# A change to a kernel

A Trainium2 kernel in Tile. Each change is traced through the code before it is run; then its result is given, and at the end why.

## The inputs

From the reference program:

~~~python
D_MODEL = 1024
BATCH = 1
SEQ = 512
DEPTH = 1
ATTN_HEADS = 8
ATTN_KV_HEADS = 2
ATTN_GROUP = ATTN_HEADS // ATTN_KV_HEADS
HEAD_DIM = 64
WINDOW = 128
BLOCK = 128
NUM_BUCKETS = 32
MAX_DISTANCE = 128
GLA_HEADS = 4
GLA_KEY_DIM = D_MODEL // 2
GLA_VAL_DIM = D_MODEL
GLA_HEAD_K = GLA_KEY_DIM // GLA_HEADS
GLA_HEAD_V = GLA_VAL_DIM // GLA_HEADS
GLA_GATE_RANK = 16
GLA_GATE_TAU = 16.0
GLA_CHUNK = 64
D_FF = -(-8 * D_MODEL // (3 * 256)) * 256
PLE_DIM = 256
EPS = 1e-6
SPLITS = (ATTN_HEADS * HEAD_DIM, ATTN_KV_HEADS * HEAD_DIM, ATTN_KV_HEADS * HEAD_DIM,
          GLA_KEY_DIM, GLA_KEY_DIM, GLA_VAL_DIM, GLA_GATE_RANK, GLA_VAL_DIM,
          D_MODEL, D_MODEL)
D_IN = (ATTN_HEADS * HEAD_DIM + 2 * ATTN_KV_HEADS * HEAD_DIM + 2 * GLA_KEY_DIM
        + 2 * GLA_VAL_DIM + GLA_GATE_RANK + 2 * D_MODEL)
kernel_name = "hybrid_swa_gla_gated_merge"
_first_inputs = setup_inputs
_narrow_inputs = setup_inputs
~~~

The reference program's inputs, by name, type and shape:

~~~text
x: float32 [1, 512, 1024]
p: float32 [1, 1, 512, 256]
w_in: float32 [1, 1024, 5904]
w_gk2: float32 [1, 16, 512]
b_gk: float32 [1, 512]
sinks: float32 [1, 8]
rel_table: float32 [32, 8]
w_proj_attn: float32 [1, 512, 1024]
w_proj_gla: float32 [1, 1024, 1024]
gla_norm: float32 [1, 256]
w_out: float32 [1, 1024, 1024]
norm_mix: float32 [1, 1024]
norm_ffn: float32 [1, 1024]
w_ffn_in: float32 [1, 1024, 5632]
w_ffn_out: float32 [1, 2816, 1024]
norm_ple: float32 [1, 1024]
w_ple_gate: float32 [1, 1024, 1024]
w_ple: float32 [1, 256, 1024]
norm_final: float32 [1024]
~~~

## The kernel

This version passes the check below. Parts that the changes do not touch are left out, as marked.

~~~python
from contextlib import ExitStack, nullcontext
from itertools import chain
import concourse.bass as bass
import concourse.tile as tile
from concourse import mybir
from concourse.masks import make_identity
from concourse._compat import with_exitstack
F32 = mybir.dt.float32
F32R = mybir.dt.float32r
U8 = mybir.dt.uint8
AF = mybir.ActivationFunctionType
ALU = mybir.AluOpType
AX = mybir.AxisListType
P = 128
S = 512
D = 1024
NT = S // P
KD = D // P
EPS = 1e-6
# ... lines 20 to 22 left out
C_QA, C_KA, C_VA = 0, 512, 640
# ... lines 24 to 53 left out
):
# ... lines 55 to 61 left out
    norm_mix, norm_ffn, norm_ple = norm_mix[0], norm_ffn[0], norm_ple[0]
    cpool = ctx.enter_context(tc.tile_pool(name="cpool", bufs=1))
    big = ctx.enter_context(tc.tile_pool(name="big", bufs=16))
    wp = ctx.enter_context(tc.tile_pool(name="wp", bufs=4))
    tp = ctx.enter_context(tc.tile_pool(name="tp", bufs=8))
    sm = ctx.enter_context(tc.tile_pool(name="sm", bufs=4))
    psum = ctx.enter_context(tc.tile_pool(name="psum", bufs=8, space=bass.MemoryType.PSUM))
    dram = ctx.enter_context(tc.tile_pool(name="dram", bufs=1, space=bass.MemoryType.DRAM))
    ALL = slice(None)
    def tok(t):
        return slice(t * P, (t + 1) * P)
    def a8(name, shape=(P, 4, S), dt=F32):
        return big.tile(list(shape), dt, tag="a8", name=name)
    def t2(name, shape=(P, 512), dt=F32):
        return tp.tile(list(shape), dt, tag="t2", name=name)
    def bank(name):
        return psum.tile([P, 512], F32, tag="ps", name=name)
    class Split:
        def __init__(self, name, n=KD):
            self.hi = [a8(f"{name}_h{i}", dt=F32R) for i in range(-(-n // 4))]
            self.lo = [a8(f"{name}_l{i}", dt=F32R) for i in range(-(-n // 4))]
        def part(self, i, *at):
            return self.hi[i][(ALL,) + at], self.lo[i][(ALL,) + at]
        def rows(self, k):
            return self.part(k // 4, k % 4, ALL)
        def tile(self, k, t):
            return self.part(k // 4, k % 4, tok(t))
    def split(dst, src, scale=None, eng=nc.vector):
        hi, lo = dst
        if scale is None:
            nc.scalar.copy(hi, src)
            eng.tensor_tensor(out=lo, in0=src, in1=hi.bitcast(F32), op=ALU.subtract)
        else:
            nc.scalar.activation(hi, src, AF.Copy, scale=scale)
            nc.vector.scalar_tensor_tensor(
                out=lo, in0=src, scalar=scale, in1=hi.bitcast(F32), op0=ALU.mult, op1=ALU.subtract
            )
    def mm3(ps, l, r, first, last):
        nc.tensor.matmul(ps, lhsT=l[0], rhs=r[0], start=first, stop=False)
        nc.tensor.matmul(ps, lhsT=l[0], rhs=r[1], start=False, stop=False)
        nc.tensor.matmul(ps, lhsT=l[1], rhs=r[0], start=False, stop=last)
# ... lines 103 to 108 left out
    wfo = w_ffn_out.rearrange("(k p) c -> p k c", p=P)
    wpgt = w_ple_gate.rearrange("(k p) c -> p k c", p=P)
    units = []
    def u_cols(name, mat, c0):
        for kh in range(2):
            units.append((f"{name}{kh}", (4, 256), [((ALL,), mat[:, 4 * kh : 4 * kh + 4, c0 : c0 + 256])]))
    def u_quad(name, mat, c0):
        units.append((name, None, [[((ALL,), mat[:, 4 * kh : 4 * kh + 4, c0 : c0 + 256])] for kh in range(2)]))
    def u_tok_quads(name, mat, c0):
        for u in range(4):
            units.append((f"{name}{u}", "toks", [mat.rearrange("p (two k) c -> p k two c", two=2)[:, u, :, c0 : c0 + 512]]))
    def u_row_quads(name, mat, k0, n, c0):
        for u in range(n // 2):
            units.append((f"{name}{u}", "rows", [mat[:, k0 + 2 * u : k0 + 2 * u + 2, c0 : c0 + 512]]))
    def u_rows(name, mat, k0, n, c0, ncol=512, per=2):
        for u in range(n // per):
            k = k0 + per * u
            units.append((f"{name}{u}", (per, ncol), [((ALL,), mat[:, k : k + per, c0 : c0 + ncol])]))
    for u in range(4):
        ks = slice(2 * u, 2 * u + 2)
        units.append(
            (
                f"v0{u}",
                (2, 400),
                [
                    ((ALL, ALL, slice(0, 128)), wk[:, ks, C_VA : C_VA + 128]),
                    ((ALL, ALL, slice(128, 400)), wk[:, ks, C_VG + 768 : C_VG + 1040]),
# ... lines 136 to 138 left out
    u_rows("v2", wk, 0, KD, C_VG + 512, 256, 4)
    units.append(("ka", (KD, 128), [((ALL,), wk[:, :, C_KA : C_KA + 128])]))
    u_tok_quads("v1", wk, C_VG)
    for i in range(2):
        halves = []
        for kh in range(2):
            halves.append([])
            for e in range(2):
                for g in range(2):
                    c0 = C_QA + (4 * g + 2 * i + e) * 64
                    dst = (ALL, ALL, slice(128 * e + 64 * g, 128 * e + 64 * g + 64))
                    halves[-1].append((dst, wk[:, 4 * kh : 4 * kh + 4, c0 : c0 + 64]))
        units.append((f"qa{i}", None, halves))
# ... lines 152 to 155 left out
    for i in range(4):
        u_cols(f"ga{i}", wk, C_GA + 256 * i)
        units.append(
            (
                f"pa{i}",
                (4, 256),
                [((slice(64 * g, 64 * g + 64),), wpa[g][:, :, 256 * i : 256 * i + 256]) for g in range(2)],
            )
        )
    for i in range(4):
        u_quad(f"gg{i}", wk, C_GG + 256 * i)
    for i in range(4):
        units.append((f"pg{i}", None, [[((ALL,), wpg[:, kh, :, 256 * i : 256 * i + 256])] for kh in range(2)]))
    for i in range(2):
        u_rows(f"wo{i}", wo, 0, KD, 512 * i)
    for i in range(2):
        u_rows(f"pl{i}", wpl, 0, 2, 512 * i)
    FFN = ((0, 8), (8, 8), (16, 6))
    for gi, (f0, nf) in enumerate(FFN):
        for i in range(nf // 2):
# ... lines 176 to 185 stand in the diff
        def __init__(self):
            self.raw, self.sums, self.ready = [], {}, []
            self.pos = 0
            self.after = None
            self.loads, self.parts = [], []
            for name, shape, pieces in units:
                first = len(self.loads)
                if shape is None:
                    self.loads += [(f"{name}r{kh}", (4, 256), src) for kh, src in enumerate(pieces)]
                    self.parts += [(f"{name}.{j}", ("cols", j), first) for j in range(4)]
                elif shape in ("rows", "toks"):
                    self.loads.append((f"{name}r", (2, 512), [((ALL,), pieces[0])]))
                    self.parts += [(f"{name}.{j}", (shape, j), first) for j in range(2)]
                else:
                    self.loads.append((f"{name}r", shape, pieces))
                    self.parts.append((name, ("all", 0), first))
        def load_to(self, i):
            while len(self.raw) <= min(i, len(self.loads) - 1):
                name, (kt, ncol), pieces = self.loads[len(self.raw)]
                t = wp.tile([P, kt, ncol], F32, tag="raw", name=name, bufs=self.RAW)
                for dst, src in pieces:
                    self.dma = nc.sync.dma_start(t[dst], src)
                self.raw.append(t)
        def sums_to(self, i):
            for name, (kind, j), r in self.parts[: i + 1]:
                if kind == "all" or j or r in self.sums:
                    continue
                def sub(out, a, b, op=ALU.subtract):
                    with tc.issue_after(self.after) if self.after else nullcontext():
                        nc.gpsimd.tensor_tensor(out=out, in0=a, in1=b, op=op)
                if kind == "cols":
                    self.load_to(r + 1)
                    w0, w1 = self.raw[r : r + 2]
                    a11, a21, a12, a22 = w0[:, :, 0:P], w0[:, :, P:], w1[:, :, 0:P], w1[:, :, P:]
                    self.sums[r] = st = [wp.tile([P, 2, 4, P], F32, tag="ws", name=f"{name}s{i}", bufs=2) for i in range(2)]
                    sub(st[0][:, 0], a21, a22, ALU.add)
                    sub(st[0][:, 1], st[0][:, 0], a11)
                    sub(st[1][:, 0], a12, st[0][:, 1])
                    sub(st[1][:, 1], a11, a21)
# ... lines 225 to 230 stand in the diff
                        sub(st[0][:, 0], a21, a22, ALU.add)
                        sub(st[0][:, 1], st[0][:, 0], a11)
                        sub(st[1][:, 0], a12, st[0][:, 1])
                        sub(st[1][:, 1], a11, a21)
                        continue
# ... lines 236 to 241 stand in the diff
                name, (kind, j), r = self.parts[n]
                self.load_to(r + 1 if kind == "cols" else r)
# ... lines 244 to 250 stand in the diff
                    if j == 0 and kind == "toks":
                        split(at(slice(0, 2)), self.raw[r][:, :, 0:256])
                        split(at(2), self.raw[r][:, 1, 256:512])
                    elif j == 0:
                        split(at(0), self.raw[r][:, 0, 0:256])
                        split(at(slice(1, 3)), self.raw[r][:, 1].rearrange("p (a b) -> p a b", a=2))
                    else:
                        for k in range(2):
                            split(at(slice(2 * k, 2 * k + 2)), self.sums[r][k])
                elif j == 0:
                    for kh in range(2):
                        split(at(kh), self.raw[r + kh][:, :, 0:P], eng=nc.gpsimd if kh and name[:2] in self.POOL else nc.vector)
                elif j == 3:
                    split(at(0), self.raw[r + 1][:, :, P:], eng=nc.gpsimd if name[:2] in self.POOL else nc.vector)
                else:
                    self.sums_to(n)
                    split(w, self.sums[r][j - 1])
                self.ready.append(w)
# ... lines 269 to 277 left out
    def aside(dst, src):
        with tc.issue_after(W.dma.ins):
            nc.sync.dma_start(dst, src)
    ident = cpool.tile([P, P], F32, name="ident")
    make_identity(nc, ident)
    ones = cpool.tile([P, 1], F32, name="ones")
    nc.gpsimd.memset(ones, 1.0)
    mhalf = cpool.tile([P, 1], F32, name="mhalf")
    nc.gpsimd.memset(mhalf, -0.5)
    orow = t2("orow", (1, P))
    nc.gpsimd.memset(orow, 1.0)
    junk = cpool.tile([P, 512], mybir.dt.bfloat16, name="junk")
    def gain_tile(dst, g):
        nc.gpsimd.dma_start(dst, g.rearrange("(o d) -> o d", o=1).broadcast_to([P, D]))
        return [(dst, ALL)]
    def rsqrt(a, name):
        r = sm.tile([P, 1], F32, tag="rstd", name=name)
        return r, nc.gpsimd.tensor_tensor(out=r, in0=a, in1=mhalf, op=ALU.pow)
    def mean_eps(ss, n, name, eps=EPS):
        r = sm.tile([P, 1], F32, tag="ms", name=name)
        nc.vector.tensor_scalar(out=r, in0=ss, scalar1=1.0 / n, scalar2=eps, op0=ALU.mult, op1=ALU.add)
        return r
    def add_mean(ss, n, rest, name):
        r = sm.tile([P, 1], F32, tag="ms2", name=name)
        nc.vector.scalar_tensor_tensor(out=r, in0=ss, scalar=1.0 / n, in1=rest, op0=ALU.mult, op1=ALU.add)
        return r
    def norm_a(src, gain, xn, name):
        s2 = sm.tile([P, 2], F32, tag="s2", name=name)
        for i in range(2):
            nc.scalar.activation(junk, src[:, i * 512 : (i + 1) * 512], AF.Square, accum_out=s2[:, i : i + 1])
        m = add_mean(s2[:, 1:2], D, mean_eps(s2[:, 0:1], D, name + "m"), name + "n")
        r, ins = rsqrt(m, name + "r")
        for g, cs in gain:
            nc.vector.scalar_tensor_tensor(out=xn[:, cs], in0=src[:, cs], scalar=r, in1=g, op0=ALU.mult, op1=ALU.mult)
        return ins
    def norm_b(xn, hT, tt, name):
        for half in range(2):
            ps = bank(f"{name}t{half}")
            for j in range(4):
                k = half * 4 + j
                nc.tensor.transpose(out=ps[:, tok(j)], in_=xn[:, tok(k)], identity=ident)
            split(hT.part(half, ALL, tok(tt)), ps.rearrange("p (j t) -> p j t", j=4))
    x0 = [a8(f"x0_{i}", (P, 2, D)) for i in range(2)]
    xn = a8("xn0", (P, 2, D))
    gmix = []
    grow = a8("grow", (1, D))
    nc.sync.dma_start(grow, norm_mix.rearrange("(o d) -> o d", o=1))
    for i in range(2):
        nc.sync.dma_start(x0[0][:, 0, i * 512 : (i + 1) * 512], x[tok(0), i * 512 : (i + 1) * 512])
    W.load_to(1)
    for t in range(1, NT):
        nc.sync.dma_start(x0[t // 2][:, t % 2, :], x[tok(t), :])
    for i in range(2):
        ps = bank(f"gm{i}")
        nc.tensor.matmul(ps, lhsT=orow, rhs=grow[:, i * 512 : (i + 1) * 512], start=True, stop=True)
        gmix.append((ps, slice(i * 512, (i + 1) * 512)))
    class HQuads(Split):
        def sums(self):
            raw = [a8(f"hr{kh}") for kh in range(2)]
            for h in (slice(0, 256), slice(256, 512)):
                for r, hi, lo in zip(raw, self.hi, self.lo):
                    nc.gpsimd.tensor_tensor(
                        out=r[:, :, h], in0=hi[:, :, h].bitcast(F32), in1=lo[:, :, h].bitcast(F32), op=ALU.add
                    )
            sub = lambda o, x, y: nc.vector.tensor_tensor(out=o, in0=x, in1=y, op=ALU.subtract)
            (r11, r12), (r21, r22) = ((r[:, :, 0:256], r[:, :, 256:512]) for r in raw)
            self.t = {x: a8(f"h_{x}", (P, 2, 4, 256), F32R) for x in ("t1", "t2", "t3", "t4")}
            for x, o, a, b in (("t1", r11, r12, r11), ("t3", r12, r22, r12), ("t2", r22, r22, r11), ("t4", r21, r22, r21)):
                sub(o, a, b)
                split((self.t[x][:, 0], self.t[x][:, 1]), o)
        def spill(self):
            self.kept = dram.tile([4, P, 2048], F32, name="h_t")
            for i, t in enumerate(self.t.values()):
                aside(self.kept[i], t.bitcast(F32).rearrange("p a k t -> p (a k t)"))
        def restore(self):
            for i, x in enumerate(self.t):
                t = a8(f"h_{x}b", (P, 2, 4, 256))
                aside(t.rearrange("p a k t -> p (a k t)"), self.kept[i])
                self.t[x] = t.bitcast(F32R)
        def q(self, x):
            if x[0] == "t":
                return self.t[x][:, 0], self.t[x][:, 1]
            return self.part(int(x[1]) - 1, ALL, slice(256 * (int(x[2]) - 1), 256 * int(x[2])))
        def at(self, x, u, ts):
            hi, lo = self.q(x)
            return hi[:, u, ts], lo[:, u, ts]
    hT = HQuads("h")
    kv = a8("kv", (P, 2, 512))
# ... lines 366 to 371 stand in the diff
    def n0b(t):
        norm_b(xn[:, t % 2, :], hT, t, f"n0_{t}")
    def tok_mms(ps, w, lhs, t, k0, nk, ncol, first, last):
        for k in range(nk):
            mm3(
                ps[:, :ncol],
                lhs.tile(k0 + k, t),
                (w[0][:, k, :], w[1][:, k, :]),
                first and k == 0,
                last and k == nk - 1,
            )
    def v0_evac(t, ps):
        nc.scalar.copy(v_a[:, t, :], ps[:, 0:128])
        nc.vector.tensor_copy(v_g[1][:, t, 256:512], ps[:, 128:384])
# ... lines 386 to 392 left out
    for t in range(NT):
        ps = bank(f"v0ps{t}")
        for u in range(4):
            if t == 0:
                us.append(W.take(f"v0{u}", 0))
            tok_mms(ps, us[u], hT, t, 2 * u, 2, 400, u == 0, u == 3)
# ... lines 399 to 403 left out
                W.split_to(W.pos + u - 1)
        v0_evac(t, ps)
    hT.sums()
    bgk = cpool.tile([P, 4], F32, name="bgk")
    glag = cpool.tile([P, 2], F32, name="glag")
    sink = cpool.tile([P, 8], F32, name="sink")
    rt = cpool.tile([32, 8], F32, name="rt")
    oh = t2("oh")
    band = t2("band")
    w2 = t2("w2")
    mraw = a8("mraw", (P, 8, P))
    nc.sync.dma_start(rt, rel_table)
    nc.sync.dma_start(oh[0:32, 0:NB], c_onehot)
    nc.sync.dma_start(band[0:8, 0:NB], c_band)
# ... lines 418 to 423 stand in the diff
    nc.vector.tensor_copy(masks, mraw)
    def tok_inner(name, lhs, k0, nk, ncol, evac, per=2):
        nu = nk // per
        pss = [bank(f"{name}ps{t}") for t in range(NT)]
        for u in range(nu):
            w = W.take(f"{name}{u}")
            for t in range(NT):
                tok_mms(pss[t], w, lhs, t, k0 + per * u, per, ncol, u == 0, u == nu - 1)
                if u == nu - 1:
                    evac(t, pss[t])
                if t % 2:
                    yield
    def tok_outer(name, lhs, k0, nk, ncol, evac, per=2, order=(0, 1, 2, 3)):
        nu = nk // per
        ws = [W.take(f"{name}{u}", 0) for u in range(nu)]
        for t in order:
            ps = bank(f"{name}ps{t}")
            for u in range(nu):
                tok_mms(ps, ws[u], lhs, t, k0 + per * u, per, ncol, u == 0, u == nu - 1)
                if u == nu - 1:
                    evac(t, ps)
                if t == order[-1]:
                    W.split_to(W.pos + u)
                if u % 2:
                    yield
    def fm_mms(ps, w, cols, rhs, k0, nk, first, last):
        for k in range(nk):
            mm3(ps, (w[0][:, k, cols], w[1][:, k, cols]), rhs.rows(k0 + k), first and k == 0, last and k == nk - 1)
    def fm_pair(name, rhs, evac):
        pss = [bank(f"{name}ps{e}") for e in range(2)]
        for kh in range(2):
            w = W.take(f"{name}{kh}")
            for e in range(2):
                fm_mms(pss[e], w, tok(e), rhs, 4 * kh, 4, kh == 0, kh == 1)
                if kh:
                    evac(e, pss[e])
                yield
    def quad_pair(name, act, c, evac):
        px, py, pz, pv = (bank(f"{name}p{x}") for x in "xyzv")
        H = (slice(0, 256), slice(256, 512))
# ... lines 464 to 467 left out
        def add(out, a, b, op=ALU.add):
            nc.vector.tensor_tensor(out=out, in0=a, in1=b, op=op)
        u2, u43 = t2(f"{name}u2"), t2(f"{name}u43")
# ... lines 471 to 473 left out
        nc.scalar.copy(p1, px[:, H[0]])
        product(py[:, H[0]], w, 1, "b21")
        add(c[0][:, H[0]], py[:, H[0]], p1)
# ... lines 477 to 479 left out
        product(pv[:, H[0]], w, 1, "t2")
        add(u2[:, H[0]], pv[:, H[0]], p1)
# ... lines 482 to 485 left out
        add(
            u43.rearrange("p (a b) -> p a b", a=2),
            pz.rearrange("p (a b) -> p a b", a=2),
            u2[:, H[0]].unsqueeze(1).broadcast_to([P, 2, 256]),
        )
        add(c[0][:, H[1]], px[:, H[1]], u43[:, H[0]])
        evac(0)
        add(c[1][:, H[1]], pz[:, H[0]], u43[:, H[1]])
# ... lines 494 to 496 left out
        add(c[1][:, H[0]], u43[:, H[1]], py[:, H[1]], ALU.subtract)
        evac(1)
        yield
    ROWS = (
        (("p1", "a11", 0), ("p2", "a12", 1), ("p3", "s4", 2)),
        (("p5", "s1", 0), ("p7", "s3", 1), ("p6", "s2", 2), ("p4", "a22", 3)),
    )
    TOKS = (
        (("p1", "b11", 0), ("p2", "b21", 1), ("p4", "t4", 2)),
        (("p5", "t1", 0), ("p6", "t2", 1), ("p3", "b22", 2), ("p7", "t3", 3)),
    )
    def quad_rows(name, act, n, evac, plan=ROWS):
        nu = n // 2
        ps = {f"p{i}": bank(f"{name}p{i}").rearrange("p (t c) -> p t c", t=2) for i in (1, 2, 3, 5, 7, 6, 4)}
        for u in range(nu):
            for j in range(2):
                w = W.take(f"{name}{u}.{j}")
                for p_, x, b in plan[j]:
                    for t in range(2):
                        mm3(
                            ps[p_][:, t],
                            act.at(x, u, tok(t)),
                            (w[0][:, b], w[1][:, b]),
                            u == 0 and t == 0,
                            u == nu - 1 and t == 1,
                        )
                yield
        add = lambda o, a, b, op=ALU.add: nc.vector.tensor_tensor(out=o, in0=a, in1=b, op=op)
        if plan is ROWS:
            d = [t2(f"{name}d{i}", (P, 2, 256)) for i in range(4)]
        else:
            d = [evac(1, 1), evac(0, 0), evac(0, 1), evac(1, 0)]
            evac = lambda *_: None
        nc.scalar.copy(d[0], ps["p1"])
        add(d[1], ps["p2"], d[0])
        evac(0, 0, d[1])
        add(d[0], ps["p6"], d[0])
        add(d[2], ps["p5"], d[0])
        add(d[2], ps["p3"], d[2])
        evac(0, 1, d[2])
        add(d[0], ps["p7"], d[0])
        add(d[3], d[0], ps["p4"], ALU.subtract)
        evac(1, 0, d[3])
        add(d[0], ps["p5"], d[0])
        evac(1, 1, d[0])
    def drive(stream, other=None, rate=1):
        for _ in stream:
            if other is not None:
                for _ in range(rate):
                    next(other, None)
    drive(tok_inner("v2", hT, 0, KD, 256, lambda t, ps: nc.scalar.copy(v_g[1][:, t, 0:256], ps[:, 0:256]), 4))
    ps = bank("bias_ps")
# ... lines 549 to 559 left out
        ps = bank("kaps")
# ... lines 561 to 576 left out
        ps = bank("gkT")
# ... lines 578 to 590 left out
        nc.scalar.activation(E, E, AF.Exp, scale=-1.0)
# ... lines 592 to 696 left out
    def gla_gate():
        for i in range(2):
            c = [t2(f"sil{i}{e}") for e in range(2)]
            def evac(e):
                aside(sild[2 * i + e], c[e])
# ... lines 702 to 710 left out
    v_g, sil, on = [None] * 2, [None] * 2, [None] * 2
# ... lines 712 to 719 left out
    def gla_head(h):
# ... lines 721 to 780 left out
        nc.scalar.activation(eg, G_, AF.Exp, scale=TAU)
# ... lines 782 to 791 left out
        nc.scalar.activation(kd, kd, AF.Exp, scale=TAU)
# ... lines 793 to 817 left out
        def output(c):
# ... lines 819 to 822 left out
            ss = sm.tile([P, 1], F32, tag="ss", name=f"os{h}{c}")
            nc.scalar.activation(junk[:, 0:256], po[:, 0:256], AF.Square, accum_out=ss)
            r, _ = rsqrt(mean_eps(ss, 256, f"om{h}{c}", EPS * P), f"or{h}{c}")
# ... lines 826 to 854 left out
        live, h, age = [], 0, 0
# ... lines 856 to 865 left out
    def gates_a():
        for i in range(4):
            sgs = {}
            def evac(e, ps):
                sgs[e] = t2(f"sga{i}{e}")
                nc.scalar.activation(sgs[e], ps, AF.Sigmoid)
# ... lines 872 to 884 left out
    class OgQuads:
        def __init__(self):
            self.b11 = a8("og_b11", (P, 2, 4, 256), F32R)
            self.two = {x: [a8(f"og_{x}{y}", (P, 2, 4, 256), F32R) for y in "hl"] for x in ("b2", "t1", "t3")}
# ... lines 889 to 894 left out
        def put(self, h, o):
            (b11, b12), (b21, b22) = ((o[:, e, 0:256], o[:, e, 256:512]) for e in range(2))
            sub = lambda o, x, y: nc.vector.tensor_tensor(out=o, in0=x, in1=y, op=ALU.subtract)
# ... lines 898 to 900 left out
            s1, s3 = (t2(f"ogs{i}{h}", (P, 2, 256)) for i in (1, 3))
# ... lines 902 to 914 left out
    def gates_g():
        for i in range(4):
            c = [t2(f"sgg{i}{e}") for e in range(2)]
            def evac(e):
                nc.scalar.activation(c[e], c[e], AF.Sigmoid)
                aside(mgd[i, 1, e], c[e])
# ... lines 921 to 929 left out
    for _ in range(4):
        next(gg)
        next(lin, None)
    for _ in lin:
# ... lines 934 to 937 left out
    for _ in ogs:
        pass
    for i in range(4):
# ... lines 941 to 944 left out
        def evac(e):
            nc.vector.tensor_tensor(out=c[e], in0=c[e], in1=mg[:, 1, e], op=ALU.mult)
            nc.vector.tensor_tensor(out=c[e], in0=c[e], in1=mg[:, 0, e], op=ALU.add)
            split(mx.rows(2 * i + e), c[e])
        drive(quad_pair(f"pg{i}", ogq, c, evac))
    class Quads:
        def __init__(self, name):
            self.name = name
            self.qs = {x: a8(f"{name}_{x}", (P, 2, 4, 256), F32R) for x in ("b11", "b21", "b22", "t1", "t2", "t3", "t4")}
            self.banks = {}
# ... lines 955 to 964 left out
        def column(self, t):
# ... lines 966 to 978 left out
            s1 = diff("t1", s12, b11)
            s2 = diff("t2", b22, s1)
# ... lines 981 to 983 left out
    class RowQuads:
        def __init__(self, name, n, spare=False):
            self.q = {"a11": (a8(f"{name}_a11", (P, 2, 4, 256), F32R), None, 0)}
            for pair in (("a12", "a22"), ("s1", "s2"), ("s3", "s4")):
                both = [a8(f"{name}_{pair[0]}{x}", (P, 2, 4, 256), F32R) for x in "hl"]
                for i, x in enumerate(pair):
                    self.q[x] = (*both, i)
            self.name = name
            self.spare = [("a11", 3), ("a12", 3), ("a22", 3)] if spare else None
        def at(self, x, j, ts=ALL):
            if x == "a21":
                x, j = self.spare[j]
            hi, lo, i = self.q[x]
            if lo is None:
                return hi[:, 0, j, ts], hi[:, 1, j, ts]
            return hi[:, i, j, ts], lo[:, i, j, ts]
        def put(self, j, c0, c1):
            h = (slice(0, 256), slice(256, 512))
            sub = lambda o, x, y, op=ALU.subtract: nc.vector.tensor_tensor(out=o, in0=x, in1=y, op=op)
            def pair(x, src):
                hi, lo, _ = self.q[x]
                split((hi[:, :, j, :], lo[:, :, j, :]), src)
            split(self.at("a11", j), c0[:, h[0]])
            pair("a12", c1.rearrange("p (a b) -> p a b", a=2))
            if self.spare:
                split(self.at("a21", j), c0[:, h[1]])
            yield
            s = t2(f"{self.name}s{j}0", (P, 2, 256))
            sub(s[:, 0], c0[:, h[1]], c1[:, h[1]], ALU.add)
            sub(s[:, 1], s[:, 0], c0[:, h[0]])
            pair("s1", s)
            yield
            s_ = t2(f"{self.name}s{j}1", (P, 2, 256))
            sub(s_[:, 0], c0[:, h[0]], c0[:, h[1]])
            sub(s_[:, 1], c1[:, h[0]], s[:, 1])
            pair("s3", s_)
            yield
        def tile(self, k, t):
            return self.at(f"a{t // 2 + 1}{k % 2 + 1}", k // 2, tok(t % 2))
    xr = [a8(f"xr{i}", (P, 2, D)) for i in range(2)]
    def xrow(t):
        return xr[t // 2][:, t % 2, :]
    for t in range(NT):
        nc.gpsimd.dma_start(xrow(t), x[tok(t), :])
    gffn = a8("gffn", (P, D))
    gffn = gain_tile(gffn, norm_ffn)
    pin = a8("pin", (P, NT, 256))
    nc.gpsimd.dma_start(pin, p.rearrange("(t p) d -> p t d", p=P))
    def add_x(i, then=None):
        def evac(t, ps):
            dst = xrow(t)[:, i * 512 : (i + 1) * 512]
            with tc.high_priority(offset=2000):
                nc.vector.tensor_tensor(out=dst, in0=dst, in1=ps, op=ALU.add)
            if then is not None:
                then(t)
        return evac
    class Normed:
        def __init__(self, gain, name, order, lag, quads=False):
            self.gain, self.name, self.order, self.lag, self.quads = gain, name, order, lag, quads
            self.xn = [a8(f"{name}xn{i}", (P, 2, D)) for i in range(lag)]
            self.hT = (Quads if quads else Split)(name)
        def at(self, t):
            i = self.order.index(t)
            return self.xn[i // 2 % self.lag][:, i % 2, :]
        def then(self, t):
            with tc.high_priority(offset=2000):
                ins = norm_a(xrow(t), self.gain, self.at(t), f"{self.name}{t}").ins
            W.after = W.after or ins
            i = self.order.index(t)
            if i >= self.lag:
                self.done(self.order[i - self.lag])
            if self.quads and i == 3:
                self.hT.column(0)
        def done(self, t):
            if self.quads:
                self.hT.transposes(self.at(t), t)
                if t == 3:
                    self.hT.column(1)
            else:
                norm_b(self.at(t), self.hT, t, f"{self.name}{t}")
    pT_ = a8("pT", (P, 2, 2, S), F32R)
    def p_transposed():
        for k in range(2):
            ps = bank(f"pt{k}")
            for t in range(NT):
                nc.tensor.transpose(out=ps[:, tok(t)], in_=pin[:, t, tok(k)], identity=ident)
            split((pT_[:, 0, k, :], pT_[:, 1, k, :]), ps)
            yield
    class PT:
        def tile(self, k, t):
            return pT_[:, 0, k, tok(t)], pT_[:, 1, k, tok(t)]
    drive(tok_inner("wo0", mx, 0, KD, 512, add_x(0)), p_transposed())
    h2 = Normed(gffn, "h2", (0, 2, 1, 3), 1, True)
    drive(tok_outer("wo1", mx, 0, KD, 512, add_x(1, h2.then), order=h2.order))
    pwd = dram.tile([NT, P, D], F32, name="pwd")
    def p_proj():
        for i in range(2):
            def evac(t, ps):
                o = t2(f"pl{i}{t}o")
                nc.scalar.copy(o, ps)
                aside(pwd[t, :, 512 * i : 512 * i + 512], o)
            yield from tok_inner(f"pl{i}", PT(), 0, 2, 512, evac)
    pp = p_proj()
    next(pp)
# ... lines 1088 to 1096 stand in the diff
                gs, us = ([t2(f"{x}{gi}{i}{e}") for e in range(2)] for x in "gu")
                def silu(e):
                    nc.scalar.activation(gs[e], gs[e], AF.Silu)
                def mult(e):
                    nc.vector.tensor_tensor(out=us[e], in0=us[e], in1=gs[e], op=ALU.mult)
                yield from quad_pair(f"fg{gi}{i}", h2.hT, gs, silu)
                yield from quad_pair(f"fu{gi}{i}", h2.hT, us, mult)
# ... lines 1104 to 1115 stand in the diff
                next(puts[0], None)
        spread(inner())
        spread(quad_rows(f"fo{gi}0", act, nf, add_quarter(0)))
# ... lines 1119 to 1176 stand in the diff
]
def _shape_constants():
    import math
    import numpy as np
    u = np.arange(NB)
    dist = 255 - u
    valid = (dist >= 0) & (dist < 128)
    d = np.clip(dist, 0, 127)
    large = 16 + (np.log(np.maximum(d, 16) / 16.0) / math.log(8.0) * 16).astype(np.int32)
    bucket = np.where(d < 16, d, np.minimum(large, 31))
    onehot = ((np.arange(32)[:, None] == bucket[None, :]) & valid[None, :]).astype(np.float32)
    band = np.repeat(np.where(valid, 0.0, NEG).astype(np.float32)[None, :], 8, axis=0)
    s, t = np.arange(P)[:, None], np.arange(P)[None, :]
    ms = [(s // (2 * b) == t // (2 * b)) & (s // b % 2 == 0) & (t // b % 2 == 1) for b in LEVELS] + [s == t]
    masks = np.stack(ms, axis=1).astype(np.float32)
    return {"c_onehot": onehot, "c_band": band, "c_masks": np.ascontiguousarray(masks)}
def kernel(**inputs):
# ... lines 1194 to 1202 left out
    for name, a in arrays.items():
        args.append(nc.dram_tensor(name, a.shape, mybir.dt.from_np(a.dtype), kind="ExternalInput").ap())
    args.append(nc.dram_tensor("out", (1, S, D), F32, kind="ExternalOutput").ap())
# ... lines 1206 to 1209 left out
~~~

## The check

Each version is built for the chip and then run in the instruction-level simulator with its race detector on. The run must end, and the outputs must be finite and agree with the reference within bounds. A version can fail by a data race, a semaphore race, a deadlock, NaN or inf, wrong values, a read of memory that it has not written, or a refusal by the build. The simulator fills memory that was never written with NaN and refuses most reads of bytes that still belong to an earlier tile. Tile gives a tile its slot at its first write; tiles of one tag take their slots in the order in which the code first writes them, while other ready work may be reordered; a deadlock over slots is found when the kernel is built. The race detector takes semaphore waits and drains, with what follows from them, as order. Queue order serves between TensorE's matmuls and transposes, except in the row-tile case below; on another engine it does not order a compute instruction's write after an earlier compute instruction's read, whatever the distance. It also counts as data races, when nothing orders them, two engines on one PSUM bank and 32-partition quadrant, reads included; two matmuls from different row tiles of one tiling mode into one bank and quadrant; and two Pool instructions in which different Q7 cores both read or both write the same 16 partitions, the cores being counted from each operand's start partition. A wait on an engine's compute instruction covers its earlier compute instructions. Most reads of SBUF or PSUM bytes last written under another tensor's name are refused, padding included.

## Change 1, to the kernel above

~~~diff
--- before.py
+++ after.py
@@ -176,10 +176,10 @@
             u_quad(f"fg{gi}{i}", wfi, (f0 + 2 * i) * P)
             u_quad(f"fu{gi}{i}", wfi, D_FF + (f0 + 2 * i) * P)
         for i in range(2):
-            (u_rows if (gi, i) == (2, 1) else u_row_quads)(f"fo{gi}{i}", wfo, f0, nf, 512 * i)
-    GATE = ((0, 512, 2), (512, 256, 4), (768, 256, 4))
-    for i, (c0, ncol, per) in enumerate(GATE):
-        u_rows(f"gt{i}", wpgt, 0, KD, c0, ncol, per)
+            u_row_quads(f"fo{gi}{i}", wfo, f0, nf, 512 * i)
+    u_rows("gt0", wpgt, 0, KD, 0, 256)
+    u_row_quads("gt1", wpgt, 0, KD, 256)
+    u_rows("gt2", wpgt, 0, KD, 768, 256, 4)
     class Weights:
         RAW, SUMS, AHEAD = 4, 5, 2
         POOL = ("qk",)
@@ -225,6 +225,8 @@
                 else:
                     self.load_to(r)
                     w = self.raw[r]
+                    if name[:2] == "gt":
+                        self.gain(name[:4], r)
                     self.sums[r] = st = [t2(f"{name}s{i}", (P, 2, 256)) for i in range(2)]
                     if kind == "toks":
                         a11, a21, a12, a22 = w[:, 0, 0:256], w[:, 0, 256:512], w[:, 1, 0:256], w[:, 1, 256:512]
@@ -236,6 +238,11 @@
                     sub(st[0], w[:, :, 256:512], w[:, 0, :].rearrange("p (a b) -> p a b", a=2))
                     sub(st[1][:, 0], w[:, 1, 256:512], st[0][:, 0])
                     sub(st[1][:, 1], st[1][:, 0], w[:, 1, 0:256])
+        def gain(self, name, r):
+            kt, ncol = self.loads[r][1]
+            k0 = int(name[3:]) * kt
+            g = gple[:, k0 : k0 + kt, :].broadcast_to([P, kt, ncol])
+            nc.gpsimd.tensor_tensor(out=self.raw[r], in0=self.raw[r], in1=g, op=ALU.mult)
         def split_to(self, i):
             while len(self.ready) <= min(i, len(self.parts) - 1):
                 n = len(self.ready)
@@ -244,7 +251,10 @@
                 shape = {"all": self.loads[r][1], "cols": (1 if j == 3 else 2, 4, P), "rows": (3 + j, 256), "toks": (3 + j, 256)}[kind]
                 w = tuple(wp.tile([P, *shape], F32R, tag=f"w{x}", name=f"{name}_{x}") for x in "hl")
                 at = lambda *k: (w[0][(ALL,) + k], w[1][(ALL,) + k])
-                if kind == "all":
+                if kind == "all" and name[:2] == "gt":
+                    self.gain(name, r)
+                    split(w, self.raw[r], eng=nc.gpsimd)
+                elif kind == "all":
                     split(w, self.raw[r])
                 elif kind in ("rows", "toks"):
                     self.sums_to(n)
@@ -366,6 +376,7 @@
     k_aT = kv[:, 0, :]
     v_a = kv[:, 1, :].rearrange("p (t d) -> p t d", t=NT)
     v_g = [a8(f"v_g{i}", (P, NT, 512)) for i in range(2)]
+    gple = cpool.tile([P, KD, 1], F32, name="gple")
     gk_low = cpool.tile([P, NT, 16], F32, name="gk_low")
     def n0a(t):
         return norm_a(x0[t // 2][:, t % 2, :], gmix, xn[:, t % 2, :], f"n0_{t}")
@@ -418,6 +429,7 @@
     nc.sync.dma_start(w2[0:16, :], w_gk2)
     nc.sync.dma_start(bgk, b_gk.rearrange("(h d) -> d h", d=P))
     nc.sync.dma_start(sink, sinks.rearrange("(o h) -> o h", o=1).broadcast_to([P, 8]))
+    nc.sync.dma_start(gple, norm_ple.rearrange("(k p o) -> p k o", p=P, o=1))
     nc.sync.dma_start(glag, gla_norm.rearrange("(j d) -> d j", d=P))
     nc.sync.dma_start(mraw, c_masks)
     masks = cpool.tile([P, 8, P], U8, name="masks")
@@ -1088,9 +1100,58 @@
     next(pp)
     h2.done(NT - 1)
     drive(pp)
+    class XQuads:
+        def __init__(self):
+            self.q, self.part, self.rs = [], {}, {}
+        def at(self, x, j, ts=ALL):
+            pair, i = {"a11": ("a1", 0), "a21": ("a1", 1), "a12": ("a2", 0), "a22": ("a2", 1)}.get(x, (f"s{(int(x[1]) + 1) // 2}", 1 - int(x[1]) % 2))
+            q = self.q[j // 2][pair]
+            return q[:, 0, i, j % 2, ts], q[:, 1, i, j % 2, ts]
+        def tile(self, k, t):
+            return self.at(f"a{t // 2 + 1}{k % 2 + 1}", k // 2, tok(t % 2))
+        def half(self, i):
+            self.q.append({x: a8(f"x{i}_{x}", (P, 2, 2, 2, 256), F32R) for x in ("a1", "a2", "s1", "s2")})
+            h = (slice(0, 256), slice(256, 512))
+            sub = lambda o, x, y, op=ALU.subtract: nc.vector.tensor_tensor(out=o, in0=x, in1=y, op=op)
+            for j in range(2):
+                def pair(x, src, eng=nc.vector):
+                    q = self.q[i][x]
+                    split((q[:, 0, :, j, :], q[:, 1, :, j, :]), src.rearrange("p (a b) -> p a b", a=2), eng=eng)
+                for x in ("a1", "a2"):
+                    c1 = bank(f"x{i}{j}{x}")
+                    k = 4 * i + 2 * j + int(x[1]) - 1
+                    for t in range(NT):
+                        nc.tensor.transpose(out=c1[:, tok(t)], in_=xrow(t)[:, tok(k)], identity=ident)
+                    if x == "a1":
+                        c0 = t2(f"x{i}{j}c")
+                        nc.scalar.copy(c0, c1)
+                        pair(x, c0, nc.gpsimd)
+                        yield
+                pair(x, c1)
+                s = t2(f"x{i}{j}s")
+                sub(s[:, h[0]], c0[:, h[1]], c1[:, h[1]], ALU.add)
+                sub(s[:, h[1]], s[:, h[0]], c0[:, h[0]])
+                pair("s1", s, nc.gpsimd)
+                yield
+                s_ = t2(f"x{i}{j}s_")
+                sub(s_[:, h[0]], c0[:, h[0]], c0[:, h[1]])
+                sub(s_[:, h[1]], c1[:, h[0]], s[:, h[1]])
+                pair("s2", s_, nc.gpsimd)
+                yield
+            for t in range(NT):
+                ss = sm.tile([P, 1], F32, tag="s2", name=f"x{i}{t}s")
+                nc.scalar.activation(junk, xrow(t)[:, 512 * i : 512 * i + 512], AF.Square, accum_out=ss)
+                if i == 0:
+                    self.part[t] = m = cpool.tile([P, 1], F32, name=f"x3{t}")
+                    nc.vector.tensor_scalar(out=m, in0=ss, scalar1=1.0 / D, scalar2=EPS, op0=ALU.mult, op1=ALU.add)
+                else:
+                    m = add_mean(ss, D, self.part[t], f"x{i}{t}m")
+                    self.rs[t] = cpool.tile([P, 1], F32, name=f"r3{t}")
+                    nc.gpsimd.tensor_tensor(out=self.rs[t], in0=m, in1=mhalf, op=ALU.pow)
+    xT = XQuads()
     for gi, (f0, nf) in enumerate(FFN):
         lastg = gi == len(FFN) - 1
-        act = RowQuads(f"act{gi}", nf, lastg)
+        act = RowQuads(f"act{gi}", nf)
         puts = [iter(())]
         def inner():
             for i in range(nf // 2):
@@ -1104,12 +1165,10 @@
                 for _ in puts[0]:
                     pass
                 puts[0] = act.put(i, *us)
-        later = []
         def add_quarter(i):
             def evac(a, b, c):
                 dst = xr[a][:, :, 512 * i + 256 * b : 512 * i + 256 * b + 256]
-                add = lambda: nc.vector.tensor_tensor(out=dst, in0=dst, in1=c, op=ALU.add)
-                later.append(add) if lastg and a else add()
+                nc.vector.tensor_tensor(out=dst, in0=dst, in1=c, op=ALU.add)
             return evac
         def spread(stream):
             for _ in stream:
@@ -1119,58 +1178,63 @@
         if not lastg:
             drive(quad_rows(f"fo{gi}1", act, nf, add_quarter(1)))
         else:
-            g2 = a8("g2", (P, 2, D))
-            gple, gfin = gain_tile(g2[:, 0, :], norm_ple), gain_tile(g2[:, 1, :], norm_final)
-            h3 = Normed(gple, "h3", (0, 1, 2, 3), 2)
-            def then(t):
-                h3.then(t)
-                while t and later:
-                    later.pop()()
-            drive(tok_outer(f"fo{gi}1", act, 0, nf, 512, add_x(1, then)))
+            drive(quad_rows(f"fo{gi}1", act, nf, add_quarter(1)), xT.half(0), 2)
     yt = a8("yt", (P, 2, D))
     pw = [a8(f"pw{i}", (P, NT, 512)) for i in range(2)]
     for i in range(2):
         aside(pw[i], pwd.rearrange("t p d -> p t d")[:, :, 512 * i : 512 * i + 512])
+    gfin = gain_tile(a8("gfin", (P, D)), norm_final)
     part, rs = {}, {}
     def finish(t):
         y = yt[:, t % 2, :]
         nc.scalar.activation(y[:, 0:384], xrow(t)[:, 0:384], AF.Copy, scale=rs[t])
         nc.vector.tensor_scalar_mul(y[:, 384:1024], xrow(t)[:, 384:1024], rs[t])
         nc.sync.dma_start(out[tok(t), :], y)
-    def ple_evac(i):
-        c0, ncol, _ = GATE[i]
-        def evac(t, ps):
-            cs = slice(c0, c0 + ncol)
-            xs = xrow(t)[:, cs]
-            sg = t2(f"sgp{i}{t}")[:, :ncol]
-            sig = nc.scalar.activation(sg, ps[:, :ncol], AF.Sigmoid)
-            nc.vector.tensor_tensor(out=sg, in0=sg, in1=pw[c0 // 512][:, t, c0 % 512 : c0 % 512 + ncol], op=ALU.mult)
-            nc.vector.tensor_tensor(out=xs, in0=xs, in1=sg, op=ALU.add)
-            ss = sm.tile([P, 1], F32, tag="ss", name=f"nf{t}{i}s")
-            nc.scalar.activation(junk[:, :ncol], xs, AF.Square, accum_out=ss)
-            if i == 0:
+    def gate(x, c0, ts, out, src):
+        nt, ncol = len(ts), 256
+        for a, t in enumerate(ts):
+            sig = nc.scalar.activation(out[:, a, :], src[:, a, :], AF.Sigmoid, scale=xT.rs[t])
+        pws = pw[c0 // 512][:, ts[0] : ts[0] + nt, c0 % 512 : c0 % 512 + ncol]
+        nc.vector.tensor_tensor(out=out, in0=out, in1=pws, op=ALU.mult)
+        nc.vector.tensor_tensor(out=x, in0=x, in1=out, op=ALU.add)
+        for a, t in enumerate(ts):
+            ss = sm.tile([P, 1], F32, tag="ss", name=f"nf{t}_{c0}s")
+            nc.scalar.activation(junk[:, :ncol], x[:, a, :], AF.Square, accum_out=ss)
+            if t not in part:
                 part[t] = cpool.tile([P, 1], F32, name=f"nf{t}")
                 nc.vector.tensor_scalar(out=part[t], in0=ss, scalar1=1.0 / D, scalar2=EPS, op0=ALU.mult, op1=ALU.add)
-            elif i == 1:
+            elif c0 < 768:
                 nc.vector.scalar_tensor_tensor(
                     out=part[t], in0=ss, scalar=1.0 / D, in1=part[t], op0=ALU.mult, op1=ALU.add
                 )
             else:
-                m = add_mean(ss, D, part[t], f"nf{t}m")
-                r, _ = rsqrt(m, f"nf{t}r")
-            nc.vector.tensor_tensor(out=xs, in0=xs, in1=gfin[0][0][:, cs], op=ALU.mult)
-            if i == 0 and t < 2:
-                h3.done(t + 2)
-            if i == 2:
+                rs[t], _ = rsqrt(add_mean(ss, D, part[t], f"nf{t}m"), f"nf{t}r")
+        g = gfin[0][0][:, c0 : c0 + ncol].unsqueeze(1).broadcast_to([P, nt, ncol])
+        nc.vector.tensor_tensor(out=x, in0=x, in1=g, op=ALU.mult)
+        return sig
+    def gate_evac(c0, final=False):
+        def evac(t, ps):
+            raw = t2(f"sg{c0}{t}", (P, 1, 256))
+            x = xr[t // 2][:, t % 2 : t % 2 + 1, c0 : c0 + 256]
+            sig = gate(x, c0, (t,), raw, ps[:, :256].rearrange("p (o c) -> p o c", o=1))
+            if final:
                 if t:
                     with tc.issue_after(sig.ins):
                         finish(t - 1)
-                rs[t] = r
                 if t == NT - 1:
                     finish(t)
         return evac
-    for i, (c0, ncol, per) in enumerate(GATE):
-        drive(tok_outer(f"gt{i}", h3.hT, 0, KD, ncol, ple_evac(i), per))
+    def gate_quarter(a, b, c):
+        c0 = 256 + 256 * b
+        gate(xr[a][:, :, c0 : c0 + 256], c0, (2 * a, 2 * a + 1), c, c)
+    g0, later = tok_inner("gt0", xT, 0, KD, 256, gate_evac(0)), xT.half(1)
+    for n in (0, 0, 1, 6):
+        next(g0)
+        for _ in range(n):
+            next(later, None)
+    drive(g0, later, 2)
+    drive(quad_rows("gt1", xT, KD, gate_quarter))
+    drive(tok_outer("gt2", xT, 0, KD, 256, gate_evac(768, True), 4))
 _INS = [
     "x", "p", "w_in", "w_gk2", "b_gk", "sinks", "rel_table", "w_proj_attn", "w_proj_gla", "gla_norm",
     "w_out", "norm_mix", "norm_ffn", "w_ffn_in", "w_ffn_out", "norm_ple", "w_ple_gate", "w_ple", "norm_final",
~~~

### Trace

**Step 1. Hunks in order.**
- Units: `fo21` becomes row quads. `gt0` is four units (2,256), `gt1` four row-quad units at columns 256..767, and `gt2` two units (4,256).
- `sums_to`: `gain` multiplies a `gt` raw tile in place before the sums go into two `t2` tiles.
- `gain`: Pool multiply of `raw` by a broadcast `gple`.
- `split_to`: whole `gt` units get the gain and a Pool subtraction.
- `gple` is a cpool tile [128,8,1], loaded by a sync DMA.
- `XQuads`: four `a8` tiles per half, `bank` transposes, `t2` temporaries, `sm` tag `s2`, and cpool `x3{t}` and `r3{t}`.
- `act2` loses `spare`, and the deferred adds go.
- `fo21` runs as `quad_rows` beside `xT.half(0)`.
- The tail has `gfin`, `gate`, `gate_evac`, `gate_quarter` and a hand-interleaved drive.

**Step 2. Is each gain row right, and applied once?** `"(k p o) -> p k o"` puts norm_ple[128k+p] at [p,k], the layout of `wpgt`. For `gt00`, `loads[r][1]` is (2,256), so k0=0; for `gt03`, k0=6. For part `gt12.0`, `name[:4]` is `gt12`, kt=2, k0=4, which matches `mat[:, k0 + 2 * u ...]`. For `gt21`, kt=4, k0=4. A row-quad unit reaches `gain` only past `if kind == "all" or j or r in self.sums: continue`, so once, and `self.sums_to(n)` precedes its raw split. Whole units are multiplied once, in `split_to`. The DMA into `gple` is coded long before any `gt` part. All operands are fp32 SBUF, legal on Pool.

**Step 3. Is the algebra the old one?** Previously the gate was sigmoid((x·r·g)W). Now it is `AF.Sigmoid, scale=xT.rs[t]` over x(gW). PSUM rows are tokens, so a [P,1] scale is per token. `half(0)` gives ss/D+EPS over columns 0..511. `half(1)` adds columns 512..1023, then pow -0.5. Equal.

**Step 4. XQuads indices.** At i=0, j=0, `a1` takes k=0 and `a2` takes k=1. The 512 tokens split as (a b), so index 0 is token half one. `a21` maps to (`a1`,1): second tokens, even k. `tile(5,3)` gives `a22`, j=2, `q[1]`, pair `a2`, index 1, `j % 2`=0; `half(1)` put k=4+0+1=5 there. For s1..s4 the formula gives (s1,0), (s1,1), (s2,0), (s2,1). The values are a21+a22, that minus a11, a11−a21, and a12−s2, exactly as in `RowQuads.put`. The default argument of `.get` is evaluated for "a11" too, and int("1") is harmless.

**Step 5. Does `half(0)` read final x?** It reads columns 0..511 of `xr`. `spread(quad_rows(f"fo{gi}0"...))` has emitted all four evacuations before. `fo21` writes columns 512..1023 only. `half(1)` starts after `fo21` is exhausted, while `gate_evac(0)` changes only columns 0..255, whose squares and transposes are already coded.

**Step 6. Banks in `fo21`.** nf=6 gives 6 yields, with two `next` calls each. First writes go p1, p2, p3, x00a1, x00a2, p5, p7, p6, p4. That is nine names for eight slots. x00a1 is last read by `nc.scalar.copy(c0, c1)`, coded before x00a2, and needs nothing from p4, so its slot serves. x00a2 ends with `s_` on trip 2. Then x01a1 is the eighth live bank beside seven, is freed by its copy, and x01a2 follows. The generator needs 7 calls and has 12, so both `part` and `q[0]` are complete.

**Step 7. The `gt0` interleave.** `tok_inner` has per=2, hence 4 units and 8 yields. Two calls run u=0 (k 0,1). The third runs half of u=1 and one call of `later`; the fourth ends u=1 and makes six more. Seven calls pass six yields and run the tail, so `xT.rs` and `q[1]` exist before u=2 reads k=4 and before the u=3 evacuations. Four gate banks plus at most two transposes fit in eight.

**Step 8. The `a8` slots.** In the last group: Quads 7, `xr` 2, `act2` 7, total 16. The four tiles of `half(0)` take slots of `h2.hT`, last read in `inner()`. Then come two `pw`, `gfin`, four of `half(1)` and `yt`. The live set at the tail is 2+4+4+2+1+1=14. No release waits on a later claimant.

**Step 9. The `t2` slots, eight.** The body of `take` is left out, so the lookahead cannot be read exactly. If sums run five parts and splits two parts ahead, four sum tiles are live at steady state. `half(0)` adds c0, s, s_, making 7; across a take only c0 and s stay, so even six sum tiles give 8. At the end of `fo20` four `d` tiles meet sums of `fo21`, the pattern that `fo00` and `fo01` already form with nf=8. At the end of `fo21` whole `gt0` units follow, with fewer sum tiles; after `gt1` come none. `gt0` evacuations use one at a time.

**Step 10. In-place evacuation.** `gate_quarter` overwrites `c`. In `quad_rows`, d[1], d[2] and d[3] are not read after their `evac`, and d[0] is evacuated last. For b=1, c0=512 and `pw[1]` columns 0..255 are used; for b=0, `pw[0]` 256..511. Both right.

**Step 11. Final norm.** `part[t]` is created at c0=0, extended at 256 and 512, and at 768 `rs[t]` is made. Each slice is squared before `gfin` multiplies it. `finish(t - 1)` holds two `rstd` tiles of four. `issue_after(sig.ins)` points at an instruction coded earlier, so it makes no cycle.

**Step 12. Operand legality and races.** Each VectorE instruction has at most one PSUM input: c1 beside c0 or s. Pool subtractions take `c0`, `s`, `s_` and raw, all SBUF; the PSUM source `pair(x, c1)` keeps VectorE. ScalarE and VectorE both read bank c1; the Trainium skill's page on PSUM counts that as a collision if simultaneous, and Tile serializes same-bank accesses of two engines. Pool operands all start at partition 0 over 128 partitions, so each core keeps its own 16. The in-place gain followed by Pool sums is tracked by tile.

**Step 13. Space.** New cpool bytes are `gple` plus eight [P,1] tiles, about 288 bytes per partition. The full total cannot be formed from the printed lines; growth is small.

**Step 14. Weighing.** No fault was found. The riskiest new access is the gate's use of `xT.rs[t]` and `q[1]` under the manual interleave; `for n in (0, 0, 1, 6)` closes it with seven calls. The residual risk is slot lookahead in the unseen `take`. The forecast is a pass.

Verdict before the run: it passes the check (chance of passing: 85 in 100).

### Result

The version passed the check.

## Why change 1 passed

A near version deadlocked:

~~~text
DeadlockException: Deadlock detected!
Tile x01a2_9693 (needed by I-9694, InstMatmult from kernel.py::1125) is waiting for a slot of tag 'ps' of pool 'psum' (bufs=8); all of that tag's slots are held by fo21p1_9567, fo21p2_9568, fo21p3_9569, fo21p4_9573, fo21p5_9570, fo21p6_9572, fo21p7_9571, x01a1_9686.
Tile gt10.0_h_9995 (needed by I-9997, InstTensorCopy from kernel.py::92) is waiting for a slot of tag 'wh' of pool 'wp' (bufs=4); all of that tag's slots are held by gt00_h_9742, gt01_h_9789, gt02_h_9847, gt03_h_9884.
[cut]
~~~

From that version to this one:

~~~diff
--- before.py
+++ after.py
@@ -1118,23 +1118,22 @@
                     q = self.q[i][x]
                     split((q[:, 0, :, j, :], q[:, 1, :, j, :]), src.rearrange("p (a b) -> p a b", a=2), eng=eng)
-                cs = []
                 for x in ("a1", "a2"):
-                    ps = bank(f"x{i}{j}{x}")
-                    k = 4 * i + 2 * j + len(cs)
+                    c1 = bank(f"x{i}{j}{x}")
+                    k = 4 * i + 2 * j + int(x[1]) - 1
                     for t in range(NT):
-                        nc.tensor.transpose(out=ps[:, tok(t)], in_=xrow(t)[:, tok(k)], identity=ident)
-                    pair(x, ps)
-                    cs.append(ps)
-                    yield
-                c0, c1 = cs
+                        nc.tensor.transpose(out=c1[:, tok(t)], in_=xrow(t)[:, tok(k)], identity=ident)
+                    if x == "a1":
+                        c0 = t2(f"x{i}{j}c")
+                        nc.scalar.copy(c0, c1)
+                        pair(x, c0, nc.gpsimd)
+                        yield
+                pair(x, c1)
                 s = t2(f"x{i}{j}s")
-                nc.scalar.copy(s[:, h[0]], c0[:, h[1]])
-                sub(s[:, h[0]], s[:, h[0]], c1[:, h[1]], ALU.add)
+                sub(s[:, h[0]], c0[:, h[1]], c1[:, h[1]], ALU.add)
                 sub(s[:, h[1]], s[:, h[0]], c0[:, h[0]])
                 pair("s1", s, nc.gpsimd)
                 yield
                 s_ = t2(f"x{i}{j}s_")
-                nc.scalar.copy(s_[:, h[0]], c0[:, h[0]])
-                sub(s_[:, h[0]], s_[:, h[0]], c0[:, h[1]])
+                sub(s_[:, h[0]], c0[:, h[0]], c0[:, h[1]])
                 sub(s_[:, h[1]], c1[:, h[0]], s[:, h[1]])
                 pair("s2", s_, nc.gpsimd)
@@ -1230,5 +1229,5 @@
         gate(xr[a][:, :, c0 : c0 + 256], c0, (2 * a, 2 * a + 1), c, c)
     g0, later = tok_inner("gt0", xT, 0, KD, 256, gate_evac(0)), xT.half(1)
-    for n in (0, 0, 2, 8):
+    for n in (0, 0, 1, 6):
         next(g0)
         for _ in range(n):
~~~

The tightest place is tag `ps`, with eight slots, while `xT.half(0)` runs beside `quad_rows` for `fo21`. Seven product banks stay live until the evacuations at the end of `quad_rows`, which leaves one slot for the transposes. In this version `nc.scalar.copy(c0, c1)` is the only reader of the `a1` bank. `pair(x, c0, nc.gpsimd)` and the later sums that need `a1` read the SBUF copy, so `x01a1` gives up its slot before `x01a2` is first written.

The near version kept both banks in `cs`. `x01a1` was then still to be read by the s and s_ sums, such as `sub(s[:, h[1]], s[:, h[0]], c0[:, h[0]])`, whose `s[:, h[0]]` is first summed with `c1`, that is with `x01a2`, when `x01a2` needed a bank. The message shows exactly this: `x01a2` waits while the holders are `fo21p1` to `fo21p7` and `x01a1`. The `wh` line, where `gt10.0_h` waits behind `gt00_h` to `gt03_h`, is likely a consequence, since the `gt0` products come after the half.

What kept the seven product banks from being evacuated first is not shown, because the message is cut. The deciding rule, from the code and the message, is `bufs` slots per tag, here eight for `ps`, each held until its tile's last reader.

On a chip. No chip run of this version is shown, and a pass in the simulator leaves that open.

The trace in hindsight. The forecast was right. Step 6 decided it: seven product banks plus one, with `x01a1` "freed by its copy". The recount agrees: six yields with two calls each give 12, the generator needs 7, and p4 can take the slot of `x00a1`. Step 7's 1+6 = 7 calls, step 8's 14 tiles and step 13's 288 bytes also hold. Step 14 named the `gt0` interleave as the riskiest place, while the near run broke at the banks that step 6 had already closed. Step 9 rested on the left-out body of `take` and on assumed counts of sum tiles. The pass settles its doubt about `t2` slots for this build only.

To carry over. When transposes are interleaved with a product that holds seven of eight PSUM slots, list the live banks at each first write and find each transposed bank's last reader. Two banks kept for later sums do not fit where one copied to SBUF and released does.
